# A change to a kernel

A Trainium2 kernel in Tile. Each change is traced through the code before it is run; then its result is given, and at the end why.

## The inputs

From the reference program:

~~~python
D_MODEL = 1024
BATCH = 1
SEQ = 2048
DEPTH = 1
GRID_W = 64
CTX_LEN = 256
N_MIXERS = 3
MIX_SHORTCONV = 0
MIX_HYENA = 1
MIX_ATTN = 2
CONV_W = 3
EPS = 1e-6
HY_ORDER = 2
HY_EMB = 33
HY_BANDS = (HY_EMB - 1) // 2
HY_FILTER_HIDDEN = 64
HY_FAST_DECAY = 0.3
HY_SLOW_DECAY = 1.5
HY_TARGET = 1e-2
HEAD_DIM = 128
N_Q_HEADS = D_MODEL // HEAD_DIM
N_KV_HEADS = 2
Q_PER_KV = N_Q_HEADS // N_KV_HEADS
AXIS_DIM = HEAD_DIM // 2
ROPE_THETA = 10000.0
Q_BLOCK = 128
N_EXPERTS = 16
EC_CAPACITY_FACTOR = 2
D_EXPERT = D_MODEL
kernel_name = "hybrid_conv_hyena_gqa_ec_moe_dit"
_drawn_inputs = setup_inputs
def setup_inputs(seed: int = 0) -> dict:
    key = jax.random.key(seed)
    ks = iter(jax.random.split(key, 40))
    D, F = D_MODEL, D_EXPERT
    nA, nB, nC = (len(_layers_of(k)) for k in range(N_MIXERS))
    QKV = (N_Q_HEADS + 2 * N_KV_HEADS) * HEAD_DIM
    def nrm(shape, s):
        return jax.random.normal(next(ks), shape, jnp.float32) * s
    return {
        "x": nrm((BATCH, SEQ, D), 1.0),
        "c": nrm((BATCH, D), 1.0),
        "ctx": nrm((BATCH, CTX_LEN, D), 1.0),
        "c_ctx": nrm((D,), 1.0),
        "ada_w": nrm((DEPTH, D, 6 * D), 0.5 * D ** -0.5),
        "ada_b": nrm((DEPTH, 6 * D), 0.01),
        "norm_g": 1.0 + nrm((DEPTH, 2, D), 0.02),
        "sc_w_in": nrm((nA, D, 3 * D), D ** -0.5),
        "sc_conv": nrm((nA, CONV_W, D), CONV_W ** -0.5),
        "sc_w_out": nrm((nA, D, D), D ** -0.5),
        "hy_w_in": nrm((nB, D, (HY_ORDER + 1) * D), D ** -0.5),
        "hy_conv": nrm((nB, CONV_W, (HY_ORDER + 1) * D), CONV_W ** -0.5),
        "hy_f_w1": nrm((nB, HY_EMB, HY_FILTER_HIDDEN), HY_EMB ** -0.5),
        "hy_f_b1": nrm((nB, HY_FILTER_HIDDEN), 0.02),
        "hy_f_w2": nrm((nB, HY_FILTER_HIDDEN, HY_FILTER_HIDDEN), HY_FILTER_HIDDEN ** -0.5),
        "hy_f_b2": nrm((nB, HY_FILTER_HIDDEN), 0.02),
        "hy_f_w3": nrm((nB, HY_FILTER_HIDDEN, 2 * HY_ORDER * D), HY_FILTER_HIDDEN ** -0.5),
        "hy_sin_freq": 1.0 + nrm((nB, HY_FILTER_HIDDEN), 0.02),
        "hy_skip": nrm((nB, HY_ORDER, D), 1.0),
        "hy_w_out": nrm((nB, D, D), D ** -0.5),
        "at_w_qkv": nrm((nC, D, QKV), D ** -0.5),
        "at_q_g": 1.0 + nrm((nC, HEAD_DIM), 0.02),
        "at_k_g": 1.0 + nrm((nC, HEAD_DIM), 0.02),
        "at_w_o": nrm((nC, N_Q_HEADS * HEAD_DIM, D), (N_Q_HEADS * HEAD_DIM) ** -0.5),
        "moe_router": nrm((DEPTH, D, N_EXPERTS), D ** -0.5),
        "moe_w_gate": nrm((DEPTH, N_EXPERTS, D, F), D ** -0.5),
        "moe_w_up": nrm((DEPTH, N_EXPERTS, D, F), D ** -0.5),
        "moe_w_down": nrm((DEPTH, N_EXPERTS, F, D), F ** -0.5),
    }
def setup_inputs(seed=0):
    import zlib
    import numpy as np
    out = dict(_drawn_inputs(seed))
    spreads = {}
    factors = {'ada_b': 3.664, 'norm_g': 4.03}
    for name, (base, spread) in spreads.items():
        noise = np.random.default_rng([zlib.crc32(name.encode()), seed]).standard_normal(out[name].shape)
        drawn = base * np.exp(spread * noise) if base else spread * noise
        out[name] = jnp.asarray(drawn.astype(out[name].dtype))
    for name, factor in factors.items():
        out[name] = (out[name] * factor).astype(out[name].dtype)
    return out
~~~

## The kernel

This version passes the check below. Parts that the changes do not touch are left out, as marked.

~~~python
from contextlib import ExitStack
import concourse.bass as bass
import concourse.tile as tile
from concourse import mybir
from concourse._compat import with_exitstack
F32 = mybir.dt.float32
F32R = mybir.dt.float32r
BF = mybir.dt.bfloat16
I32 = mybir.dt.int32
U16 = mybir.dt.uint16
AF = mybir.ActivationFunctionType
ALU = mybir.AluOpType
AX = mybir.AxisListType
PSUM = bass.MemoryType.PSUM
P = 128
D = 1024
L = 2048
E = 16
CAP = 256
KD = D // P
NB = L // P
# ... lines 22 to 33 left out
N_GROUP = 7
AHEAD = 4
def dram(src, offset, ap):
    return bass.AP(tensor=src.tensor, offset=src.offset + offset, ap=ap)
@with_exitstack
def block_kernel(ctx: ExitStack, tc, x, c, ada_w, ada_b, norm_g, w_in, conv, w_out, router, wg, wu, wd, out):
    nc = tc.nc
    ctx.enter_context(tc.manual_schedule())
    consts = ctx.enter_context(tc.tile_pool(name="consts", bufs=1))
# ... lines 43 to 45 left out
    small = ctx.enter_context(tc.tile_pool(name="small", bufs=2))
    n_raw, n_split = 3, 8
    vscr = tc.dram_tile([P, KD, L], F32, name="vscr")
    hscr = tc.dram_tile([L, D], F32, name="hscr")
    hhalf = tc.dram_tile([L, 2, D], U16, name="hhalf")
    fscr = tc.dram_tile([N_GROUP, KD // 2, P, QT], F32, name="fscr")
    rows = tc.dram_tile([3, D], F32, name="rows")
# ... lines 53 to 61 left out
    def row_cols(name, parts, eng=nc.sync):
# ... lines 63 to 65 left out
        for src, offset, n in parts:
            eng.dma_start(t[r:r + n], dram(src, offset, [[P, n], [1, P]]))
# ... lines 68 to 78 left out
    nc.vector.tensor_scalar(s_col, s_col, 1.0, None, op0=ALU.add)
# ... lines 80 to 83 left out
    g2b = consts.tile([P, D], F32, name="g2b")
# ... lines 85 to 93 left out
    def constants(scratch):
        before = consts.tile([P, P], BF, name="before")
        nc.vector.tensor_scalar(before, jp, 0.0, None, op0=ALU.is_gt)
# ... lines 97 to 112 left out
        same, _ = group_of("same", 3, E - 1, [[1, E], [0, 8]])
# ... lines 114 to 118 left out
        mult = consts.tile([P, 5], F32, name="mult")
        nc.gpsimd.iota(mult, pattern=[[4, 5]], base=1, channel_multiplier=0, allow_small_or_imprecise_dtypes=True)
        nc.vector.tensor_scalar(mult, mult, repf, None, op0=ALU.add)
        stepq = consts.tile([P, N_FEW[0] + N_FEW[1], 3], F32, name="stepq")
        biasq = consts.tile([P, N_FEW[0] + N_FEW[1], 2], F32, name="biasq")
        for i in range(N_FEW[0] + N_FEW[1]):
# ... lines 125 to 128 left out
            nc.gpsimd.tensor_scalar(biasq[:, i], mult[:, 3:5], -st, 0.5 * unit, op0=ALU.mult, op1=ALU.add)
# ... lines 130 to 139 left out
            nc.gpsimd.memset(step[:, i:i + 1], st)
            for j in range(2):
                nc.gpsimd.memset(bias[:, i, j:j + 1], 0.5 * (float(1 << LOW) if i < N_HI else 1.0) - (j + 2) * st)
        need = consts.tile([P, 3], F32, name="need")
        nc.gpsimd.memset(need[:, 0:1], float(CAP))
        nc.gpsimd.memset(need[:, 1:3], float(2 * CAP - L))
        zero1 = consts.tile([P, 4], F32, name="zero1")
        nc.gpsimd.memset(zero1, 0.0)
        cnts = [consts.tile([P, 4], F32R, name=f"cnt{i}") for i in range(2)]
        zero1 = zero1[:, 0:1]
        aux = consts.tile([P, E, NB, 5], BF, name="aux")
        nc.gpsimd.iota(aux[:, :, :, 0], pattern=[[0, E], [0, NB]], base=0, channel_multiplier=1,
                       allow_small_or_imprecise_dtypes=True)
        nc.gpsimd.iota(aux[:, :, :, 1], pattern=[[0, E], [1, NB]], base=0, channel_multiplier=0,
                       allow_small_or_imprecise_dtypes=True)
        quick = sameq, rep, stepq, biasq, needq
        return before, ones_b, tri, slot_r, step, bias, need, zero1, cnts, aux, same, quick
    pieces, n_load, n_high, n_done = [], 6, 6, 6
    ws_of = {}
# ... lines 159 to 167 stand in the diff
        if more and more[1] % (n_raw + 2) < 2:
            t = more[0].tile([P] + shape, F32, name="raw", tag="raw", bufs=2)
        else:
            t = wpool.tile([P] + shape, F32, name="raw", tag="raw", bufs=n_raw)
        if more:
            more[1] += 1
# ... lines 174 to 179 stand in the diff
            load_piece(n_load)
            n_load += 1
    def split_high(i):
        nonlocal n_high
        while n_high <= min(i, len(pieces) - 1):
            load_to(n_high)
            t = wpool.tile([P, 2] + pieces[n_high][3], F32R, name="ws", tag="ws", bufs=n_split)
            nc.scalar.activation(t[:, 0], raws[n_high], AF.Copy)
            ws_of[n_high] = t
            n_high += 1
    def split_low(i, eng=None, part=0, n=1):
        nonlocal n_done
        split_high(i)
        t, raw = ws_of[i], raws[i]
        w = pieces[i][3][-1] // n
        s = slice(part * w, (part + 1) * w)
# ... lines 196 to 201 stand in the diff
        while n_done <= min(i, len(pieces) - 1):
            split_low(n_done, eng)
    r_of_last = []
# ... lines 205 to 211 stand in the diff
    w_o = [add_piece(w_out, k * P * D, [[D, P], [1, D]], [D]) for k in range(KD)]
    w_moe = {}
    def add_moe(m, e, h):
        for kk in range(KD // 2):
            for mm_ in (m if isinstance(m, tuple) else (m,)):
                w_moe[mm_, e, h, kk] = add_piece((wg, wu, wd)[mm_], (e * D + 2 * kk * P) * D + h * QT,
                                                 [[D, P], [P * D, 2], [1, QT]], [2, QT])
    for e in range(E + 1):
        for h in range(2):
            if e < E:
                add_moe((0, 1), e, h)
            if e:
                add_moe(2, e - 1, h)
    def rstd_of(src, junk, eng=None):
        ss = small.tile([P, 2], F32, name="ss", tag="ss", bufs=4)
        if eng:
            eng.scalar_tensor_tensor(junk, src, 1.0, src, op0=ALU.mult, op1=ALU.mult, accum_out=ss[:, 0:1])
        else:
            nc.scalar.activation(junk, src, AF.Square, accum_out=ss[:, 0:1])
        nc.gpsimd.tensor_scalar(ss[:, 1:2], ss[:, 0:1], 1.0 / D, EPS, op0=ALU.mult, op1=ALU.add)
# ... lines 232 to 234 left out
    def keys_of(tile_, pS, low):
        n = pS.shape[1]
# ... lines 237 to 243 left out
    def small_tile(name, bufs=2, n=1, dt=F32):
# ... lines 245 to 251 left out
    def search_few(scratch, keys, work):
        sameq, rep, stepq, biasq, needq = quick
        n = keys.shape[2]
        found = []
        for part in range(2):
            key = keys[:, 0]
            if part:
                nc.vector.scalar_tensor_tensor(key, key, found[0], keys[:, 1], op0=ALU.add, op1=ALU.add)
# ... lines 260 to 262 left out
            for i in range(N_FEW[part]):
# ... lines 264 to 266 left out
                for j in (3, 4, 0, 1, 2):
                    hit = scratch(j, n)
                    if j < 3:
                        nc.vector.scalar_tensor_tensor(hit, key, neg, stepq[:, it, j:j + 1].to_broadcast([P, n]),
                                                       op0=ALU.add, op1=ALU.is_ge, accum_out=cnt[:, j:j + 1])
# ... lines 272 to 281 left out
                if not last:
                    nbase = small_tile("nbase", n=2)
                    nc.vector.tensor_scalar(nbase, biasq[:, it + 1], neg, None, op0=ALU.add)
# ... lines 285 to 287 left out
                if not last:
                    nb = small_tile("nb", n=2)
                    nc.vector.scalar_tensor_tensor(nb, hd[:, 20:21].to_broadcast([P, 2]), -st, nbase, op0=ALU.mult,
                                                   op1=ALU.add)
                nn = small_tile("neg", 4)
                nc.vector.tensor_scalar(nn, hd[:, 20:21], -st, neg, op0=ALU.mult, op1=ALU.add)
                neg = nn
            found.append(neg)
# ... lines 296 to 302 left out
    with tc.tile_pool(name="mix", bufs=1) as mix, ExitStack() as ctx_mixd:
        def b4(name, shape=[P, D]):
            return mix.tile(shape, F32, name=name, tag="b4", bufs=4)
        def hl_tile(shape, dt=F32R, name="hl"):
            return mix.tile(shape, dt, name=name, tag="hl", bufs=18)
        def big_tile(shape, dt=F32R, name="ws"):
            return wpool.tile(shape, dt, name=name, tag="ws", bufs=n_split)
        chan = ExitStack()
        cvp = chan.enter_context(tc.tile_pool(name="chan", bufs=1))
        def wide(name, shape=[P, 2 * QT + 4], dt=F32):
            return cvp.tile(shape, dt, name=name, tag="wide", bufs=6)
        def m2(name, n=QT, dt=F32):
            return wide(name, [P, n], dt)
        def junk_tile():
            return m2("junk", D, BF)
        carry = mix.tile([P, KD, 3], F32, name="carry")
        mix.tile([P, 24], F32, name="mixpad")
        nc.gpsimd.memset(carry, 0.0)
        hl, xq = {}, {}
        def load_x(q, b0=0, b1=4):
            xq.setdefault(q, [])
            pair_ = None
            for b in range(b0, b1):
                if q == 1:
                    pair_ = big_tile([P, 2, D], F32, "xt") if b % 2 == 0 else pair_
                    t = pair_[:, b % 2]
                else:
                    t = b4("xt")
                nc.sync.dma_start(t, x[0, q * QT + b * P:q * QT + (b + 1) * P, :])
                xq[q].append(t)
        def norm_x(q, b, eng=None, r=None):
            t = xq[q][b]
            r = r or rstd_of(t, junk_tile())
            if eng is nc.scalar:
# ... lines 337 to 344 left out
        def scale_x(q, k):
            pt, full = pt_hl.pop((q, k)), m2("full")
            t = hl[q, k] = hl_tile([P, 2, QT])
# ... lines 348 to 357 left out
        def load_ada_cols(g):
            k0, n = groups[g]
            ada_t[g] = []
            for r in range(0, KD, 2):
                t = hl_tile([P, 2, 2, n * P], F32)
                ada_t[g].append(t)
                for j in range(2):
                    nc.sync.dma_start(t[:, j], dram(ada_w, (r + j) * P * 6 * D + k0 * P,
                                                    [[6 * D, P], [D, 2], [1, n * P]]))
        def ada_row(g, r):
            return ada_t[g][r // 2][:, r % 2].rearrange("p h c -> p (h c)")
        def ada_cols(g, r0, r1):
            for r in range(r0, r1):
# ... lines 371 to 376 left out
                else:
                    nc.vector.scalar_tensor_tensor(ada_a[g], ada_row(g, r), s_col[:, r:r + 1], ada_a[g],
                                                   op0=ALU.mult, op1=ALU.add)
            if r1 == KD:
                ada_t.pop(g)
# ... lines 382 to 391 left out
        def ada_sum(g):
            ada_mm(g, ada_a.pop(g), ones_f[:, 0:1])
        def ada_fix(g, j):
# ... lines 395 to 398 left out
            if j == groups[g][1] - 1:
                pcols.pop(g)
# ... lines 401 to 408 left out
        def in_out(ps, q, ct):
# ... lines 410 to 414 left out
            u = m2("u", QT + 3)
            nc.gpsimd.tensor_copy(u[:, 0:2], carry[:, ct, 0:2])
            nc.vector.tensor_mul(u[:, 2:2 + QT], cs, pv)
            if last:
                nc.gpsimd.memset(u[:, QT + 2:QT + 3], 0.0)
            y = m2("y", QT + 1)
            nc.scalar.activation(y[:, 0:n], u[:, 1:1 + n], AF.Copy, scale=cw[1][:, ct:ct + 1])
            nc.vector.scalar_tensor_tensor(y[:, 0:n], u[:, 0:n], cw[0][:, ct:ct + 1], y[:, 0:n],
                                           op0=ALU.mult, op1=ALU.add)
            nc.vector.scalar_tensor_tensor(y[:, 0:n], u[:, 2:2 + n], cw[2][:, ct:ct + 1], y[:, 0:n],
                                           op0=ALU.mult, op1=ALU.add)
            nc.vector.tensor_mul(y[:, 1:n], y[:, 1:n], pb[:, 0:n - 1])
            t0 = q * QT
            if q:
                nc.gpsimd.tensor_mul(y[:, 0:1], y[:, 0:1], carry[:, ct, 2:3])
                nc.gpsimd.dma_start(vscr[:, ct, t0 - 1:t0 - 1 + n], y[:, 0:n])
            else:
                nc.gpsimd.dma_start(vscr[:, ct, 0:n - 1], y[:, 1:n])
# ... lines 433 to 444 stand in the diff
                if k == 0:
                    ada_dst[g] = b4("dst")
                dst = ada_dst[g]
            if k == 0:
                ada_acc[g] = b4("acc")
                nc.vector.tensor_scalar(ada_acc[g], t, s_col[:, 0:1], None, op0=ALU.mult)
            else:
                nc.vector.scalar_tensor_tensor(ada_acc[g], t, s_col[:, k:k + 1], ada_acc[g], op0=ALU.mult, op1=ALU.add)
            if k == 0:
                bcast_load(dst, ada_b, g * D)
        def ada_end(g, dst):
            for h in range(2):
                pt = tp.tile([P, QT], F32, name="pt", tag="tp")
# ... lines 458 to 466 stand in the diff
            return [mm.tile([P, QT], F32, name="pm", tag="mm") for _ in range(3)]
        w_pair, w_raw = {}, {}
        def W_chan(ps_, ct):
            if ps_ == 0 and ct < 2:
                return lambda k, m: tuple(w_pair[m, k // 4][:, j, k % 4, ct * P:(ct + 1) * P] for j in range(2))
            return lambda k, m: tuple(ws_of[w_chan[ps_, ct, m]][:, j, k] for j in range(2))
        def load_w(g):
            for m in range(3):
                if g == 0:
                    w_raw[m, 0] = wpool.tile([P, 4, 2 * P], F32, name="raw", tag="raw", bufs=n_raw)
                elif g == 2:
                    w_raw[m, 1] = hl_tile([P, 4, 2 * P], F32)
                nc.sync.dma_start(w_raw[m, g // 2][:, 2 * (g % 2):2 * (g % 2) + 2],
                                  dram(w_in, 2 * g * P * 3 * D + m * D, [[3 * D, P], [3 * D * P, 2], [1, 2 * P]]))
        def part_w(g, m):
            return w_pair[m, g // 2], w_raw[m, g // 2], slice(2 * (g % 2), 2 * (g % 2) + 2)
        def high_w(g, ms=range(3)):
            for m in ms:
# ... lines 485 to 502 left out
        vrow, nr = row_cols("v_row", [(ada_b, 0, 16), (norm_g, 0, 8), (conv, 0, 24)], nc.gpsimd)
        rs = [rstd_of(xq[0][b], junk_tile(), nc.vector if b % 2 else None) for b in range(3)]
        norm_x(0, 0, nc.scalar, rs[0])
        rs.append(rstd_of(xq[0][3], junk_tile(), nc.vector))
# ... lines 507 to 513 left out
        nc.vector.scalar_tensor_tensor(A0, bsc_col, 1.0, g0_col, op0=ALU.add, op1=ALU.mult)
# ... lines 515 to 548 left out
            else:
                rs = [rstd_of(xq[1][b], junk_tile()) for b in range(4)]
                for b in range(4):
                    norm_x(1, b, None, rs[b])
            mm_pair(0, k + 1)
            if g < 2:
                load_ada_cols(g + 2)
                load_w(g + 2)
            if g == 1:
                load_x(1)
            if more_g:
                ada_sum(g + 1)
                low_w(g + 1, 0)
            else:
                in_out(pair[0], 0, 0)
                to_hl(1, 0)
            mm_pair(1, k + 1)
        to_hl(1, 1)
        to_hl(1, 2)
# ... lines 568 to 573 stand in the diff
        def full_x(q, k, dst):
            pt = pt_hl.pop((q, k))
            nc.scalar.activation(dst, pt, AF.Identity, scale=A1[:, k:k + 1], bias=sh1[:, k:k + 1])
        def save_full(q, j):
            t = hl_tile([P, 2, QT], F32, "fx")
            for h in range(2):
                turn_x(q, j + 4 * h)
                full_x(q, j + 4 * h, t[:, h])
            for h in range(2):
                nc.gpsimd.dma_start(fscr[group_of_k[q, h], j], t[:, h])
        def load_other(j):
            rows_F[j] = hl_tile([P, 2, QT], F32, "fy")
            for h in range(2):
                nc.sync.dma_start(rows_F[j][:, h], fscr[(B11, B21)[h], j])
        def save_sums(j):
            lo = rows_F.pop(j)
            hi = hl_tile([P, 2, QT], F32, "fx")
            for h in range(2):
                turn_x(3, j + 4 * h)
                full_x(3, j + 4 * h, hi[:, h])
            nc.gpsimd.dma_start(fscr[B22, j], hi[:, 1])
            t = wide("tsum", [P, 2, QT])
            nc.vector.tensor_sub(t[:, 0], hi[:, 0], lo[:, 0])
            nc.gpsimd.dma_start(fscr[T1, j], t[:, 0])
            nc.vector.tensor_sub(t[:, 1], hi[:, 1], t[:, 0])
            nc.gpsimd.dma_start(fscr[T2, j], t[:, 1])
            nc.vector.tensor_sub(hi[:, 0], hi[:, 1], hi[:, 0])
            nc.gpsimd.dma_start(fscr[T3, j], hi[:, 0])
# ... lines 602 to 613 stand in the diff
                for j in range(2):
                    grp[g, 2 * i + j] = t[:, j]
                return
            for j in range(2):
# ... lines 618 to 623 stand in the diff
        def piece_done(i):
            nonlocal n_high, n_done
# ... lines 626 to 632 stand in the diff
            t = blk[n] = hl_tile([P, 2, KD // 2, P], name="sb")
            p, h = ((b, 1), (a, 0), (b, 1), (b, 1), (a, 1), (a, 0), (b, 0))[i]
            full = raw_half(p, h)
            if i == 2:
                nc.vector.tensor_add(full, raw_half(b, 0), full)
            elif i == 3:
                nc.vector.tensor_sub(full, full, raw_half(a, 0))
            elif i == 5:
                nc.vector.tensor_sub(full, full, raw_half(b, 0))
                nc.vector.tensor_sub(raw_half(b, 0), raw_half(a, 1), raw_half(b, 1))
            nc.scalar.activation(t[:, 0], full, AF.Copy)
            nc.vector.tensor_sub(t[:, 1], full, t[:, 0].bitcast(F32))
            if i > 4:
                piece_done(p)
        def product(o, n, first):
            t, g = blk.pop(n), n % N_GROUP
            for j in range(KD // 2):
                r = grp[g, j]
                last = j == KD // 2 - 1
# ... lines 652 to 658 stand in the diff
            o = v[:, 2:2 + 2 * QT]
            nc.vector.tensor_mul(o, c[:, 2:2 + 2 * QT], o)
            nc.gpsimd.tensor_copy(v[:, 0:2], carry[:, ct, 0:2])
            nc.gpsimd.memset(v[:, 2 * QT + 2:2 * QT + 3], 0.0)
            n = 2 * QT + 1
            nc.scalar.activation(c[:, 0:n], v[:, 1:1 + n], AF.Copy, scale=cw[1][:, ct:ct + 1])
        def conv_rest(ct, c, v):
            n = 2 * QT + 1
            nc.vector.scalar_tensor_tensor(c[:, 0:n], v[:, 0:n], cw[0][:, ct:ct + 1], c[:, 0:n],
# ... lines 668 to 676 stand in the diff
            n = N_GROUP * u + i
            if i in (0, 1, 2, 4):
                st[i] = mm.tile([P, QT], F32, name="pm", tag="mm")
            o = st[(0, 1, 2, 1, 4, 1, 2)[i]]
            product(o, n, i in (0, 1, 2, 4))
            if i == 1:
                st["x"] = wide("cx")
            if i == 2:
                st["y"] = wide("cy")
            x, y = st.get("x"), st.get("y")
            q0, q1 = slice(2, 2 + QT), slice(2 + QT, 2 + 2 * QT)
            if i in (1, 2, 3, 5):
                dst = {1: (x, q0), 2: (y, q1), 3: (x, q1), 5: (y, q0)}[i]
                nc.scalar.activation(dst[0][:, dst[1]], o, AF.Copy)
            elif i == 4:
                nc.vector.tensor_add(x[:, q0], x[:, q0], o)
            elif i == 6:
                nc.vector.tensor_add(y[:, q1], y[:, q1], y[:, q0])
                nc.vector.tensor_add(y[:, q0], y[:, q0], st[0])
# ... lines 696 to 719 stand in the diff
            nxt = w_chan[0, ct, 2]
            split_to(min(end_plain, nxt + (1 if q % 2 == 0 else 3)))
            if i in (x_step, x_step + 3):
                load_x(2 if i == x_step else 3)
            last_i = len(steps) - 1
            ps = new_banks()
            for k in range(KD):
                in_mm(ps, q, W_chan(0, ct), k)
                if (ct, q) == (0, 1) and k + 3 < KD:
                    to_hl(1, k + 3)
                if i in (x_step, x_step + 3) and k in (2, 3, 4, 5):
                    norm_x(2 if i == x_step else 3, k - 2)
                if i == x_step + 1 and k % 2 == 1:
                    save_full(2, k // 2)
                if i == x_step + 3 and k == 7:
                    load_other(0)
                if i in (x_step + 4, x_step + 5) and k in (1, 5):
                    j = 2 * (i - x_step - 4) + k // 4
# ... lines 738 to 753 stand in the diff
                nc.sync.dma_start(rt, dram(router, 0, [[E, P], [E * P, KD], [1, E]]))
# ... lines 755 to 770 stand in the diff
            vb_of[tb] = hl_tile([P, KD, P], F32)
            nc.sync.dma_start(vb_of[tb], vscr[:, :, tb * P:(tb + 1) * P])
        def out_split(tb):
            vb = vb_of.pop(tb)
            vh = hl_tile([P, KD, P])
            vl = hl_tile([P, KD, P])
            nc.scalar.activation(vh, vb, AF.Copy)
# ... lines 778 to 783 stand in the diff
                st = {}
            if n + AHEAD < n_steps:
# ... lines 786 to 816 stand in the diff
        chan.close()
        mixd = ctx_mixd.enter_context(tc.tile_pool(name="mixd", bufs=1, reuse_waits="tile"))
        def m2(name, n=QT, dt=F32):
            return mixd.tile([P, n], dt, name=name, tag="m2", bufs=5)
        def b4(name, shape=[P, D]):
            if name == "xt":
                return mixd.tile(shape, F32, name=name, tag="xt", bufs=3)
            return hl_tile(shape, F32, name)
        junk = mixd.tile([P, D], BF, name="junk")
        xt_of, u_of, ps_of, pl_of, hT_, ex_of, ss_of, r_of, pt_of = ({} for _ in range(9))
        def half(h):
            return slice(h * QT, (h + 1) * QT)
        def out_load_x(tb):
            xt_of[tb] = b4("xt")
            nc.sync.dma_start(xt_of[tb], x[0, tb * P:(tb + 1) * P, :])
        def out_mm(tb, k, hs=(0, 1)):
            ps = ps_of.setdefault(tb, {})
            vh, vl = vs_of[tb]
            w = ws_of[w_o[k]]
# ... lines 836 to 842 left out
        def out_res(tb, h, soon=None):
            if h == 0:
                u_of[tb] = b4("u")
                ss_of[tb] = small.tile([P, 4], F32, name="ss", tag="ss", bufs=4)
            xt, u, ss, s = xt_of[tb], u_of[tb], ss_of[tb], half(h)
            if soon:
# ... lines 849 to 852 left out
                nc.vector.tensor_mul(gA, ps_of[tb][h], g1b[:, s])
# ... lines 854 to 856 left out
            nc.vector.tensor_mul(u[:, s], ps_of[tb][h], g1b[:, s])
            nc.vector.tensor_add(xt[:, s], u[:, s], xt[:, s])
            nc.scalar.activation(junk[:, s], xt[:, s], AF.Square, accum_out=ss[:, h:h + 1])
            nc.vector.tensor_mul(u[:, s], xt[:, s], A2b[:, s])
        def out_rms(tb):
            ss = ss_of.pop(tb)
            nc.gpsimd.tensor_add(ss[:, 2:3], ss[:, 0:1], ss[:, 1:2])
            nc.gpsimd.tensor_scalar(ss[:, 3:4], ss[:, 2:3], 1.0 / D, EPS, op0=ALU.mult, op1=ALU.add)
# ... lines 865 to 871 left out
        def halves_out(tb, u, hs=slice(0, 2)):
            if hs.start == 0:
                uh_of[tb] = hl_tile([P, 2, D], U16)
            uh = uh_of[tb]
            nc.scalar.activation(uh[:, hs], u.bitcast(U16).rearrange("p (d h) -> p h d", h=2)[:, hs], AF.Copy)
            if hs.stop == 2:
                nc.sync.dma_start(hhalf[tb * P:(tb + 1) * P], uh)
                if tb < N_DMA:
                    tr_of[tb] = hl_tile([P, 2 * KD, P], U16)
                    nc.sync.dma_start_transpose(tr_of[tb], uh.rearrange("p h d -> p (h d)"))
        tr_of = {}
        def router_join(tb):
            tr = tr_of.pop(tb).rearrange("p (h k) t -> p h (k t)", h=2)
            full = hl_tile([P, KD, P], F32)
# ... lines 886 to 888 left out
            hi, lo = hT_[tb] = hl_tile([P, KD, P]), hl_tile([P, KD, P])
# ... lines 890 to 895 left out
        def out_h2(tb):
            xt, u = xt_of.pop(tb), u_of.pop(tb)
            for s in (half(0), half(1)):
                nc.vector.scalar_tensor_tensor(u[:, s], u[:, s], r_of[tb][0], sh2b[:, s], op0=ALU.mult, op1=ALU.add)
# ... lines 900 to 902 left out
        def router_t_high(tb, g):
            u = u_of[tb]
            if g == 0:
                hT_[tb] = hl_tile([P, KD, P]), hl_tile([P, KD, P])
# ... lines 907 to 910 left out
        def router_t_low(tb, g):
            s = slice(4 * g, 4 * g + 4)
            nc.vector.tensor_sub(hT_[tb][1][:, s], pt_of.pop((tb, g)), hT_[tb][0][:, s].bitcast(F32))
# ... lines 914 to 932 left out
        def router_four(b0):
# ... lines 934 to 943 left out
            nc.vector.tensor_reduce(sm[:, 4:8], ex, axis=AX.X, op=ALU.add)
# ... lines 945 to 958 left out
        def router_sm(tb):
            pl = pl_of.pop(tb)
            sm = small.tile([P, 3], F32, name="sm", tag="sm", bufs=4)
            lg = small.tile([P, E], F32, name="lg", tag="lg", bufs=2)
            r = r_of.pop(tb)[1]
# ... lines 964 to 976 left out
        def router_gate(tb):
            a, ex = affh[:, tb // 8, :, tb % 8], ex_of.pop(tb)
# ... lines 979 to 983 left out
        def shift_logits():
            st = b4("st")
            for g in range(2):
                pt = tp.tile([P, 4, P], F32, name="pt", tag="tp")
                for j in range(4):
                    nc.tensor.transpose(pt[:, j], sh2b[:, (4 * g + j) * P:(4 * g + j + 1) * P], identf)
# ... lines 990 to 1011 left out
                router_sm(tb - 2)
                router_gate(tb - 2)
            if k in (4, 5) and tb >= N_DMA:
                router_t(tb, k - 4)
            joins = k == 5 and 1 <= tb < N_DMA + 1
            if k == 5 and tb + 2 < NB:
                out_split(tb + 2)
            if joins:
                parts = router_join(tb - 1)
            if k == 5:
                out_h2(tb)
            if joins:
                router_low(tb - 1, parts)
            if k == 7:
                if tb >= N_DMA:
                    router_mm(tb)
                halves_out(tb, u_last[0])
        for tb in range(NB - 1):
            if tb + 2 < NB:
# ... lines 1031 to 1036 stand in the diff
                elif k == 3:
                    shift_logits()
                elif k == 5:
                    out_split(1)
        tb = NB - 1
        out_load_x(tb)
        for k in range(KD):
            out_mm(tb, k, (0,))
            behind(tb - 1, k)
        for k in range(KD):
            out_mm(tb, k, (1,))
            if k == 0:
                out_res(tb, 0)
                router_sum(tb - 1)
                router_sm(tb - 1)
                router_gate(tb - 1)
            if k == 4:
                gA, xA = m2("gA"), m2("xA")
                nc.vector.tensor_mul(gA, g1b[:, half(1)], A2b[:, half(1)])
                nc.vector.tensor_mul(xA, xt_of[tb][:, half(1)], A2b[:, half(1)])
# ... lines 1057 to 1069 left out
        def spare(it):
            if it < 4:
                s = slice(it * CAP, (it + 1) * CAP)
                nc.vector.scalar_tensor_tensor(u[:, s], u[:, s], r, sh2b[:, s], op0=ALU.mult, op1=ALU.add)
# ... lines 1074 to 1084 left out
    def search(key, base, unit, n):
        neg, nb = zero1, bias[:, base]
        for i in range(n):
            st = unit * 4.0 ** (n - 1 - i)
            cnt = cnts[i % 2]
            for j in range(3):
                hit = route.tile([P, CAP], BF, name="hit", tag="hit", bufs=3)
                if j == 0:
                    nc.vector.scalar_tensor_tensor(hit, key, neg, step[:, base + i:base + i + 1].to_broadcast([P, CAP]),
                                                   op0=ALU.add, op1=ALU.is_ge, accum_out=cnt[:, 0:1])
# ... lines 1095 to 1097 left out
            if i + 1 < n:
                nbase = small_tile("nbase2", n=2)
                nc.vector.tensor_scalar(nbase, bias[:, base + i + 1], neg, None, op0=ALU.add)
# ... lines 1101 to 1107 left out
            nc.vector.tensor_scalar(nn, hd[:, 3:4], -st, neg, op0=ALU.mult, op1=ALU.add)
            if i + 1 < n:
                nb = small_tile("nb2", n=2)
                nc.vector.scalar_tensor_tensor(nb, hd[:, 3:4].to_broadcast([P, 2]), -st, nbase, op0=ALU.mult,
                                               op1=ALU.add)
# ... lines 1113 to 1115 left out
    def slots(e0, n, T, name):
# ... lines 1117 to 1119 left out
        slot = route.tile([P, n, NB], F32, name="slot" + name, bufs=1)
# ... lines 1121 to 1125 left out
        rows = min(4, n) * 2 * NB
        cols = [ge[:, 4 * g:4 * g + min(4, n)].rearrange("p e m b -> p (e m b)") for g in range(max(1, n // 4))]
        pcount = tp.tile([rows, len(cols)], F32, name="pcount", tag="tp")
        for g, t in enumerate(cols):
            nc.tensor.matmul(pcount[:, g:g + 1], t, ones_b, start=(g == 0), stop=True, skip_group_check=True)
        count = route.tile([rows, len(cols)], BF, name="count" + name, bufs=1)
        nc.vector.tensor_copy(count, pcount)
        nc.vector.tensor_tensor(blk(slot), af, Tb, op=ALU.is_lt)
        yield
        prefix = tp.tile([P, n, 2, NB], F32, name="prefix", tag="tp")
        for g, t in enumerate(cols):
            o = prefix[:, 4 * g:4 * g + min(4, n)].rearrange("p e m b -> p (e m b)")
            nc.tensor.matmul(o, before, t, start=(g == 0), stop=False, skip_group_check=True)
            nc.tensor.matmul(o, count[:, g:g + 1].to_broadcast([rows, P]), tri[0:rows, 0:rows], start=False, stop=True,
# ... lines 1140 to 1142 left out
        nc.vector.scalar_tensor_tensor(slot, slot, float(2 * L), place[:, :, 0], op0=ALU.mult, op1=ALU.add)
# ... lines 1144 to 1149 left out
        nc.vector.scalar_tensor_tensor(row, mask[:, :, :, 1], float(-P), slot, op0=ALU.mult, op1=ALU.add)
# ... lines 1151 to 1155 left out
    def search_all():
# ... lines 1157 to 1161 left out
        nc.vector.scalar_tensor_tensor(keys[:, 0], keys[:, 0], t_hi, keys[:, 1], op0=ALU.add, op1=ALU.add)
# ... lines 1163 to 1167 left out
    moe = ctx.enter_context(tc.tile_pool(name="moe", bufs=1, reuse_waits="tile"))
# ... lines 1169 to 1181 left out
    def pick(e):
        oh, ax = oh_of.pop(e)
# ... lines 1184 to 1189 left out
        nc.vector.scalar_tensor_tensor(idx, pk[:, :, 1], float(P), pk[:, :, 0], op0=ALU.mult, op1=ALU.add)
        xs_of[e] = []
        for s in range(2):
            if e:
                xs, src = moe.tile([P, 2 * D], U16, name="xs", tag="xs", bufs=2), hhalf.rearrange("t h d -> t (h d)")
            else:
                xs, src = moe.tile([P, D], F32, name="xs", tag="xs", bufs=2), hscr
            nc.gpsimd.indirect_dma_start(
                out=xs, out_offset=None, in_=src,
                in_offset=bass.IndirectOffsetOnAxis(ap=idx[:, s:s + 1], axis=0))
            xs_of[e].append(xs)
        gate = small.tile([P, 2], F32, name="gate", tag="gate", bufs=4)
        nc.vector.tensor_add(gate, pk[:, :, 2], pk[:, :, 3])
        nc.vector.tensor_add(gate, gate, pk[:, :, 4])
        idx_of[e], gate_of[e] = idx, gate
# ... lines 1205 to 1221 left out
    def join(e, s):
        tr = tr_of.pop((e, s)).rearrange("p (h k) t -> p h (k t)", h=2)
# ... lines 1224 to 1231 left out
    def gate_up(e, fh, between=lambda k: None):
# ... lines 1233 to 1236 left out
        for kk in range(KD // 2):
            for j in range(2):
# ... lines 1239 to 1242 left out
                while n_done <= min(n, len(pieces) - 1):
# ... lines 1244 to 1266 left out
    def index_parts(parts):
        ixs = small_tile("tbits", n=3, dt=I32)
        for i, (s, c0, n) in enumerate(parts):
            ix = ix_of[s, c0] = ixs[:, i:i + 1]
            nc.vector.tensor_scalar(ix, idx_of[E - 1][:, s:s + 1], float(D // n), float(c0 // n), op0=ALU.mult,
                                    op1=ALU.add)
    def scatter_part(s, c0, n):
# ... lines 1274 to 1276 left out
        st = nc.gpsimd.indirect_dma_start(
            out=out.rearrange("b t (c d) -> (b t c) d", d=n), out_offset=bass.IndirectOffsetOnAxis(ap=ix, axis=0),
            in_=ot_of[E - 1][s][:, c0:c0 + n], in_offset=None, compute_op=ALU.add)
        for b in parts_of_last:
            tc.declare_no_dep(st.ins, b.ins, reason="an expert's rows are distinct")
        parts_of_last.append(st)
    def last_down(ps, product):
        ots = ot_of[E - 1]
        def finish(s, o, c0, n):
            nc.vector.scalar_tensor_tensor(ots[s][:, c0:c0 + n], o, gate_of[E - 1][:, s:s + 1], g2b[:, c0:c0 + n],
# ... lines 1287 to 1301 left out
    def down(e, dh, between=lambda kk: None):
# ... lines 1303 to 1309 left out
        for kk in range(KD // 2):
            between(kk)
            split_to(w_moe[2, e, dh, kk] + n_split - 1)
# ... lines 1313 to 1319 left out
        if dh == 0:
            ot_of[e] = [moe.tile([P, D], F32, name="ot", tag="ot", bufs=3) for _ in range(2)]
        ots = ot_of[e]
        c0 = slice(dh * H, (dh + 1) * H)
        for s in range(2):
            nc.vector.scalar_tensor_tensor(ots[s][:, c0], ps[s], gate_of[e][:, s:s + 1], g2b[:, c0],
# ... lines 1326 to 1331 left out
        if dh == 1:
            for s in range(2):
                if s:
                    nc.gpsimd.memset(spacer, 0.0)
                st = nc.gpsimd.indirect_dma_start(
                    out=out_rows, out_offset=bass.IndirectOffsetOnAxis(ap=idx_of[e][:, s:s + 1], axis=0),
                    in_=ots[s], in_offset=None, compute_op=ALU.add)
                if s == 0:
                    scat[e] = st
                else:
                    tc.declare_no_dep(st.ins, scat[e].ins, reason="an expert's rows are distinct")
# ... lines 1343 to 1346 left out
    more[:] = [moe, 0]
# ... lines 1348 to 1357 left out
    split_to(first + 3)
# ... lines 1359 to 1388 left out
_INS = ["x", "c", "ada_w", "ada_b", "norm_g", "sc_w_in", "sc_conv", "sc_w_out", "moe_router",
        "moe_w_gate", "moe_w_up", "moe_w_down"]
def kernel(**inputs):
# ... lines 1392 to 1396 left out
    for name in _INS:
        a = np.ascontiguousarray(inputs[name])
        arrays[f"in_{name}_dram"] = a
        args.append(nc.dram_tensor(f"in_{name}_dram", a.shape, mybir.dt.from_np(a.dtype), kind="ExternalInput").ap())
    args.append(nc.dram_tensor("out_0_dram", (1, L, D), F32, kind="ExternalOutput").ap())
# ... lines 1402 to 1405 left out
~~~

## The check

Each version is built for the chip and then run in the instruction-level simulator with its race detector on. The run must end, and the outputs must be finite and agree with the reference within bounds. A version can fail by a data race, a semaphore race, a deadlock, NaN or inf, wrong values, a read of memory that it has not written, or a refusal by the build. The simulator fills memory that was never written with NaN and refuses most reads of bytes that still belong to an earlier tile. Tile gives a tile its slot at its first write; tiles of one tag take their slots in the order in which the code first writes them, while other ready work may be reordered; a deadlock over slots is found when the kernel is built. The race detector takes semaphore waits and drains, with what follows from them, as order. Queue order serves between TensorE's matmuls and transposes, except in the row-tile case below; on another engine it does not order a compute instruction's write after an earlier compute instruction's read, whatever the distance. It also counts as data races, when nothing orders them, two engines on one PSUM bank and 32-partition quadrant, reads included; two matmuls from different row tiles of one tiling mode into one bank and quadrant; and two Pool instructions in which different Q7 cores both read or both write the same 16 partitions, the cores being counted from each operand's start partition. A wait on an engine's compute instruction covers its earlier compute instructions. Most reads of SBUF or PSUM bytes last written under another tensor's name are refused, padding included.

## Change 1, to the kernel above

~~~diff
--- before.py
+++ after.py
@@ -159,9 +159,9 @@
     def add_piece(src, offset, ap, shape):
         pieces.append((src, offset, ap, shape))
         return len(pieces) - 1
-    raws, more = {}, []
+    raws, more, extra = {}, [], []
     def depth():
-        return n_raw + (2 if more else 0)
+        return n_raw + (2 if more else 0) + len(extra)
     load_by = [nc.sync]
     def load_piece(i):
         src, offset, ap, shape = pieces[i]
@@ -174,6 +174,14 @@
         load_by[0].dma_start(t, dram(src, offset, ap))
         raws[i] = t
     load_end = [6]
+    def load_here(t):
+        nonlocal n_load
+        i = n_load
+        src, offset, ap, shape = pieces[i]
+        nc.sync.dma_start(t, dram(src, offset, ap))
+        raws[i] = t
+        extra.append(i)
+        n_load += 1
     def load_to(i):
         nonlocal n_load
         while n_load <= min(i, len(pieces) - 1, load_end[0] - 1):
@@ -196,6 +204,8 @@
         (eng or nc.vector).tensor_sub(t[:, 1, ..., s], raw[..., s], t[:, 0, ..., s].bitcast(F32))
         if part == n - 1:
             raws.pop(i)
+            if i in extra:
+                extra.remove(i)
             n_done += 1
             load_to(i + depth())
     def split_to(i, eng=None):
@@ -205,7 +215,7 @@
     w_chan = {}
     units = []
     for c in range(0, KD, 2):
-        units += [((0, c), (0, c + 1)), ((1, c), (2, c)), ((1, c + 1), (2, c + 1))]
+        units += [((1, c), (2, c)), ((1, c + 1), (2, c + 1)), ((0, c), (0, c + 1))]
     for ps_, order in enumerate(([(m, ct) for ct in range(KD) for m in range(3)], [x for u in units for x in u])):
         for m, ct in order:
             w_chan[ps_, ct, m] = add_piece(w_in, m * D + ct * P, [[3 * D, P], [3 * D * P, KD], [1, P]], [KD, P])
@@ -433,12 +443,12 @@
             if not last:
                 nc.gpsimd.tensor_copy(carry[:, ct, 0:2], u[:, QT:QT + 2])
                 nc.vector.tensor_copy(carry[:, ct, 2:3], pb[:, QT - 1:QT])
-        def bcast_load(dst, src, off):
-            nc.sync.dma_start(dst, dram(src, off, [[0, P], [1, D]]))
-        ada_acc, ada_in, ada_dst = {}, {}, {}
-        def ada_load(g, k):
+        def bcast_load(dst, src, off, eng=nc.sync):
+            eng.dma_start(dst, dram(src, off, [[0, P], [1, D]]))
+        ada_acc, ada_in, ada_dst, ada_g = {}, {}, {}, []
+        def ada_load(g, k, eng=nc.sync):
             ada_in[g, k] = b4("aw")
-            nc.sync.dma_start(ada_in[g, k], ada_w[0, k * P:(k + 1) * P, g * D:(g + 1) * D])
+            eng.dma_start(ada_in[g, k], ada_w[0, k * P:(k + 1) * P, g * D:(g + 1) * D])
         def ada_add(g, k, dst=None):
             t = ada_in.pop((g, k))
             if dst is None:
@@ -458,9 +468,7 @@
                 nc.tensor.matmul(pt, ones_f, ada_acc[g][:, h * QT:(h + 1) * QT], start=True, stop=True)
                 nc.vector.tensor_add(dst[:, h * QT:(h + 1) * QT], pt, dst[:, h * QT:(h + 1) * QT])
             if g == 4:
-                gt = b4("gt")
-                bcast_load(gt, norm_g, D)
-                nc.vector.scalar_tensor_tensor(dst, dst, 1.0, gt, op0=ALU.add, op1=ALU.mult)
+                nc.vector.scalar_tensor_tensor(dst, dst, 1.0, ada_g.pop(), op0=ALU.add, op1=ALU.mult)
             if g < 5:
                 nc.gpsimd.dma_start(rows[g - 2:g - 1], dst[0:1])
         def new_banks():
@@ -568,6 +576,18 @@
         load_end[0] = len(pieces)
         load_to(n_done + n_raw - 1)
         pend = (pair[1], 0, 1)
+        def ada_step(g, t):
+            if t == KD + 1:
+                ada_end(g, ada_dst[g])
+            if 0 < t <= KD:
+                ada_add(g, t - 1)
+            if (g, t) == (4, KD):
+                ada_g.append(b4("gt"))
+                bcast_load(ada_g[0], norm_g, D, nc.gpsimd)
+            if t == 0:
+                ada_load(g, 0, nc.gpsimd)
+            if t + 1 < KD:
+                ada_load(g, t + 1, nc.gpsimd)
         T4, B11, T1, T2, B21, T3, B22 = range(N_GROUP)
         group_of_k = {(2, 0): B11, (2, 1): B21, (3, 1): B22}
         rows_F = {}
@@ -602,12 +622,19 @@
             nc.vector.tensor_sub(lo[:, 1], lo[:, 1], t[:, 1])
             nc.gpsimd.dma_start(fscr[T4, j], lo[:, 1])
         grp, full_of = {}, {}
-        def load_full(g, i):
+        halves = [(T4, 0), (T4, 1), (B11, 0), (B11, 1), (T1, 0), (T1, 1), (B21, 0), (B21, 1), (T3, 0), (T3, 1),
+                  (T2, 0), (T2, 1), (B22, 0), (B22, 1)]
+        in_big = [(T4, 0), (T4, 1), (B11, 0), (B11, 1), (T1, 0), (T2, 0), (T2, 1), (B22, 0)]
+        def load_full(s):
+            if s >= len(halves):
+                return
+            g, i = halves[s]
             full_of[g, i] = b4("fu", [P, 2, QT])
             nc.sync.dma_start(full_of[g, i], fscr[g, 2 * i:2 * i + 2].rearrange("j p t -> p j t"))
-        def split_full(g, i):
+        def split_full(s):
+            g, i = halves[s]
             f = full_of.pop((g, i))
-            if g <= T2:
+            if (g, i) in in_big:
                 t = big_tile([P, 2, 2, QT], name="tg")
                 nc.scalar.activation(t[:, :, 0], f, AF.Copy)
                 nc.vector.tensor_sub(t[:, :, 1], f, t[:, :, 0].bitcast(F32))
@@ -618,6 +645,9 @@
                 t = grp[g, 2 * i + j] = hl_tile([P, 2, QT], name="tg")
                 nc.scalar.activation(t[:, 0], f[:, j], AF.Copy)
                 nc.vector.tensor_sub(t[:, 1], f[:, j], t[:, 0].bitcast(F32))
+        def refill(s):
+            split_full(s)
+            load_full(s + 4)
         blk = {}
         def raw_half(i, h):
             return raws[i][:, 4 * h:4 * h + 4]
@@ -626,7 +656,7 @@
             raws.pop(i)
             n_high = n_done = i + 1
             load_to(i + depth())
-        first_s = w_chan[1, 0, 0]
+        first_s = w_chan[1, 0, 1]
         def make_block(n):
             u, i = divmod(n, N_GROUP)
             a, b = first_s + 2 * u, first_s + 2 * u + 1
@@ -652,7 +682,7 @@
                 nc.tensor.matmul(o, t[:, 0, j], r[:, 0], start=(first and j == 0), stop=False, skip_group_check=True)
                 nc.tensor.matmul(o, t[:, 1, j], r[:, 0], start=False, stop=False, skip_group_check=True)
                 nc.tensor.matmul(o, t[:, 0, j], r[:, 1], start=False, stop=last, skip_group_check=True)
-        gates, later = {}, {}
+        convs, later = {}, {}
         def at(n, f):
             later.setdefault(n, []).append(f)
         def conv_start(ct, c, v):
@@ -668,9 +698,10 @@
                                            op0=ALU.mult, op1=ALU.add)
             nc.vector.scalar_tensor_tensor(c[:, 0:n], v[:, 2:2 + n], cw[2][:, ct:ct + 1], c[:, 0:n],
                                            op0=ALU.mult, op1=ALU.add)
-        def conv_gate(ct, c):
+        def conv_gate(ct, gate):
             n = 2 * QT + 1
-            nc.vector.tensor_mul(c[:, 1:n], c[:, 1:n], gates.pop(ct)[:, 2:2 + n - 1])
+            c = convs.pop(ct)
+            nc.vector.tensor_mul(c[:, 1:n], c[:, 1:n], gate[:, 2:2 + n - 1])
             nc.gpsimd.tensor_mul(c[:, 0:1], c[:, 0:1], carry[:, ct, 2:3])
             nc.gpsimd.dma_start(vscr[:, ct, L - n:L], c[:, 0:n])
         def unit_step(u, i, st):
@@ -696,24 +727,27 @@
                 nc.vector.tensor_add(x[:, q1], x[:, q1], o)
                 (m, ct), (_, ct2) = units[u]
                 if m == 0:
-                    gates[ct], gates[ct2] = x, y
+                    at(n + 1, lambda: conv_gate(ct, x))
+                    at(n + 2, lambda: conv_gate(ct2, y))
                 else:
+                    convs[ct] = x
                     at(n + 1, lambda: conv_start(ct, x, y))
                     at(n + 2, lambda: conv_rest(ct, x, y))
-                    at(n + 3, lambda: conv_gate(ct, x))
         end_plain = w_chan[0, KD - 1, 2]
         steps = [(ct, q) for ct in range(KD) for q in range(2) if q or ct > 1]
         todo, ready = [(5, k) for k in range(KD)], []
-        x_step = 5
+        x_step, done = 5, False
         for i, (ct, q) in enumerate(steps):
             in_out(*pend)
             if i == 5:
                 for t in cnts:
                     nc.vector.tensor_copy(t, zero1.to_broadcast([P, 4]))
+            if done:
+                ada_end(5, g2b)
+            done = False
             for g, k in ready:
                 ada_add(g, k, g2b)
-                if k == KD - 1:
-                    ada_end(g, g2b)
+                done = k == KD - 1
             ready, todo = todo[:2], todo[2:]
             for g, k in ready:
                 ada_load(g, k)
@@ -738,16 +772,21 @@
                     save_sums(j)
                     if j < 3:
                         load_other(j + 1)
-                if i == last_i - 1 and k == 7:
+                if 1 <= i - x_step - 5 <= 3 and k % 2 == 1:
+                    ada_step(3, 4 * (i - x_step - 6) + k // 2)
+                if i == last_i - 2 and k == 7:
                     for s in range(4):
-                        load_full(s // 2, s % 2)
+                        load_full(s)
+                if i == last_i - 1:
+                    if k in (1, 2, 4, 5, 7):
+                        refill((1, 2, 4, 5, 7).index(k))
+                    if k in (3, 6):
+                        make_block((3, 6).index(k))
                 if i == last_i:
-                    if k in (1, 3, 5, 6):
-                        make_block((1, 3, 5, 6).index(k))
-                    if k in (1, 2, 4, 6, 7):
-                        s = (1, 2, 4, 6, 7).index(k)
-                        split_full(s // 2, s % 2)
-                        load_full((s + 4) // 2, s % 2)
+                    if k in (1, 2, 3, 6, 7):
+                        refill(5 + (1, 2, 3, 6, 7).index(k))
+                    if k in (4, 5):
+                        make_block(k - 2)
             pend = (ps, q, ct)
             if i == 3:
                 before, ones_b, tri, slot_r, step, bias, need, zero1, cnts, aux, same, quick = constants(m2)
@@ -755,16 +794,9 @@
                 nc.scalar.activation(rts[:, :, 0], rt, AF.Copy)
                 nc.vector.tensor_sub(rts[:, :, 1], rt, rts[:, :, 0].bitcast(F32))
         at(0, lambda: in_out(*pend))
-        for s in range(5, 2 * N_GROUP):
-            n = (0, 0, 1, 1, 2, 2, 3, 4, 4)[s - 5]
-            def refill(g=s // 2, i=s % 2):
-                split_full(g, i)
-                if 2 * g + i + 4 < 2 * N_GROUP:
-                    load_full((2 * g + i + 4) // 2, i)
-            at(n, refill)
-        todo = [(g, k) for g in (2, 3, 4) for k in range(KD)]
+        for n in range(4):
+            at(n, lambda s=10 + n: refill(s))
         n_steps = N_GROUP * len(units)
-        ready, fin = [], []
         st = {}
         bc = {}
         def out_load(tb):
@@ -778,6 +810,7 @@
             nc.vector.tensor_sub(vl, vb, vh.bitcast(F32))
             vs_of[tb] = vh, vl
         vb_of, vs_of = {}, {}
+        W_LOADS, W_SPLITS = (3, 2), {3: 0, 1: 2, 0: 3}
         for n in range(n_steps):
             u, i = divmod(n, N_GROUP)
             if i == 0:
@@ -786,31 +819,29 @@
                 make_block(n + AHEAD)
             for f in later.pop(n, []):
                 f()
-            if n >= 5 and n % 3 == 2:
-                for g in fin:
-                    ada_end(g, ada_dst[g])
-                fin = []
-                for g, k in ready:
-                    ada_add(g, k)
-                    if k == KD - 1:
-                        fin = [g]
-                ready, todo = todo[:1], todo[1:]
-                for g, k in ready:
-                    ada_load(g, k)
+            if n >= 6 and n % 4 == 2:
+                t = n // 4 - 1
+                if t < KD + 2:
+                    ada_step(2, t)
+                if t >= KD:
+                    ada_step(4, t - KD)
             unit_step(u, i, st)
             left = n_steps - 1 - n
-            if left < 5:
-                split_to(w_o[(1, 3, 5, 6, 7)[4 - left]])
+            if left == 5:
+                for g, name in ((2, "g1b"), (4, "A2b"), (3, "sh2b")):
+                    bc[g] = b4(name)
+                    nc.gpsimd.dma_start(bc[g], bass.AP(tensor=rows.tensor, offset=rows.offset + (g - 2) * D, ap=[[0, P], [1, D]]))
             if left == 4:
                 out_load(0)
-            if left == 2:
+            if left in W_LOADS:
+                load_here(hl_tile([P, D], F32, "wr"))
+            if left in W_SPLITS:
+                split_to(w_o[W_SPLITS[left]])
+            if left == 1:
                 out_split(0)
-            if left == 1:
                 out_load(1)
-                for g, name in ((2, "g1b"), (4, "A2b"), (3, "sh2b")):
-                    bc[g] = b4(name)
-                    nc.sync.dma_start(bc[g], bass.AP(tensor=rows.tensor, offset=rows.offset + (g - 2) * D, ap=[[0, P], [1, D]]))
         g1b, A2b, sh2b = bc[2], bc[4], bc[3]
+        split_to(w_o[5])
         for n in sorted(later):
             for f in later[n]:
                 f()
@@ -1031,6 +1062,7 @@
                 out_load(tb + 2)
             out_load_x(tb)
             for k in range(KD):
+                split_to(w_o[min(k + 5, KD - 1)])
                 out_mm(tb, k)
                 if tb:
                     behind(tb - 1, k)
~~~

### Trace

1. The hunks, in order.
 - `load_here`, `extra` and `depth()` allow weight pieces to be loaded into a caller's tile.
 - `units` order becomes (1,c)(2,c); (1,c+1)(2,c+1); (0,c)(0,c+1).
 - `bcast_load` and `ada_load` take an engine, and `ada_g` holds the norm row.
 - `ada_step` replaces the ready/fin lists, in tag `b4` (bufs 4).
 - `halves`, `in_big` and `refill` reorder the group loads over tags `b4`, `ws` and `hl`.
 - `first_s` and `convs` follow the unit order.
 - The plain loop gets `ada_step(3, …)`, earlier `load_full`, and `make_block` one step earlier.
 - The unit loop gets refills 10..13, ada steps 2 and 4, an earlier `bc`, `load_here` and W_SPLITS.
 - The output loop gets `split_to(w_o[min(k + 5, KD - 1)])`.

2. Unit order. The first piece added is (m=1, ct=0), so `first_s = w_chan[1, 0, 1]` is the first index. Is a convolution gated before it exists? For c=0, unit 0 sets `convs[0]` at n=6, with start at 7 and rest at 8. Unit 1 does the same for channel 1 at 13, 14 and 15. Unit 2 ends at n=20 and gates at 21 and 22. Both lambdas capture locals of one `unit_step` call. Tag `wide` has 6 slots: the x of units 0 and 1 plus x and y of unit 2 make 4, and the next x comes at i=1 after the first gate. The last gates run in `for n in sorted(later)`. This closes.

3. Weight loads at the end, with w_o numbered 0..7. The last `make_block` is at left=4. Its `piece_done(b)` makes n_done=0 and loads 0, 1, 2.
 - left=3: `load_here` takes 3, extra has 1, and `split_to(0)` gives `load_to(0+4)`, so piece 4 goes into raw.
 - left=2: `load_here` takes 5.
 - left=1: the splits of 1 and 2 load 6 and 7. Raw holds 4, 6, 7, which is three.
 - left=0: 3 is split and leaves `extra`.
 - After the loop, 4 and 5 are split, and piece 8 takes the raw slot that 4 freed.
 The output loop reaches 5, 6, 7 at k=0, 1, 2. No index is skipped.

4. Tag `ws`, 8 slots. `in_big` lists eight halves. At step (7,0) three pieces of channel 7 are live and refills 0..4 add five, which makes 8. Halves 10, 11 and 12 come at n=0, 1, 2, after the plain matmuls. At the end T4 frees two after left=6 and B11 two after left=5, before `w_o[0]` at left=3. This closes.

5. Tag `hl`, 18 slots. At step 12 hl[0,*] and hl[1,*] make 16, and two blocks make 18. At step 13 the eight slots of hl[0,*] take refills 5, 6, 7 (six tiles) and blocks 2, 3. The four tiles of k=6, 7 take slots of hl[1,0..3], whose matmuls are earlier. In the unit loop 12 group tiles and 5 blocks make 17. At left=4 `out_load(0)` follows the last product of T1, which frees more. Enough.

6. Tag `b4`, 4 slots, is now shared by `ada_step(3, …)` and the "fu" tiles. `steps` has 1+1+12=14 entries, so last_i=13. `1 <= i - x_step - 5 <= 3` gives i=11, 12, 13 with t=0..11. At i=11:
 - k=1, t=0: aw0 and aw1 are loaded.
 - k=3, t=1: acc and dst are created, and aw2 goes into aw0's slot.
 - k=5, t=2: aw3.
 - k=7, t=3: add of aw2, load of aw4.
 Live now are aw3, aw4, acc and dst, so all four are taken. The earlier user xq[3] had its last `turn_x` at i=10.

7. In the same k=7, after `ada_step`, the loop `for s in range(4): load_full(s)` asks for four more `b4` tiles. Is there a way out? Requests on the tag are served in code order: fu0, fu1, fu2, fu3, then at i=12 aw5 (k=1), fu4 (k=1), fu5 (k=2), aw6 (k=3), fu6 (k=4), aw7 (k=5), fu7 (k=5). So aw6 is the eighth request. acc and dst stay until t=9 at i=13.

8. Releases in code order at i=12:
 - k=1: add of aw3 (1), refill 0 (2).
 - k=2: refill 1 (3).
 - k=3: add of aw4 (4).
 - k=4: refill 2 (5).
 - k=5: add of aw5 (6), refill 3 (7).
 Up to there each finds its tile: fu0 by release 1, fu1 by 2, fu2 by 3, fu3 by 4, aw5 by 5, fu4 by 6, fu5 by 7.

9. At k=7 the code issues `ada_step(3, 7)` before `refill(4)`. `ada_add(3, 6)` is a VectorE `scalar_tensor_tensor` reading aw6, which needs an eighth release. The next release in code order is that add itself. The one behind it is refill 4, whose last read is a VectorE `tensor_sub` after the add on the same queue. The Trainium skill's PSUM page states that the VectorE queue is strict FIFO, so in the written order the add waits for aw6 and aw6 waits for the add or for what stands behind it.

10. Could the build move `refill(4)`'s subtraction before the add? It would be ready, as fu4 has a slot and its ScalarE copy can run. That would free a slot, and the same inversion recurs at i=13 k=1 between `add(3,7)` with aw7 and refill 5. However, `tc.manual_schedule()` is entered at the top of the kernel, and no printed line allows a VectorE instruction to pass another. The way out rests on reordering that the code does not show.

11. The rest of `b4`. `ada_step(2, 0)` begins at n=6, after refill 13 at n=3. At n=42 `ada_end(2)` precedes `ada_add(4, 0)`, and the gt row follows the last add of group 4. `bc` at n=78 follows `ada_end(4)` at n=74, whose `rows` write precedes the read of the same DRAM tile. The moved DMAs use the Pool queue without cast, which is legal.

12. Weighing. Weight indices, units, `ws` and `hl` close. The `b4` tag is overcommitted by four loads while two accumulating tiles hold two slots, and in written order the eighth request waits for itself. The likeliest first failure is a slot deadlock at build; reordering of ready VectorE work is the one thing that could avert it.

Verdict before the run: it deadlocks (chance of passing: 44 in 100).

### Result

The version deadlocked.

~~~text
DeadlockException: Deadlock detected!
Tile aw_2367 (needed by I-2368, InstDMACopy from kernel.py::451) is waiting for a slot of tag 'b4' of pool 'mix' (bufs=4); all of that tag's slots are held by acc_2245, dst_2244, fu_2341, fu_2355.
If the tiles on a line above must be live at the same time, raise bufs= for their tag or give some of them another tag.
  line 1434, in kernel: with tile.TileContext(nc) as tc:
~~~

## Trying a fix

Step 9 found this fault. The two `fu` tiles beside `acc_2245` and `dst_2244` match fu4 and fu5, so `aw_2367`, loaded in `ada_load`, is likely aw6, the eighth request. Group 3's `aw` tiles must leave `b4` (bufs=4).

~~~diff
--- before.py
+++ after.py
@@ -448,5 +448,5 @@
         ada_acc, ada_in, ada_dst, ada_g = {}, {}, {}, []
         def ada_load(g, k, eng=nc.sync):
-            ada_in[g, k] = b4("aw")
+            ada_in[g, k] = wide("aw", [P, D]) if g == 3 else b4("aw")
             eng.dma_start(ada_in[g, k], ada_w[0, k * P:(k + 1) * P, g * D:(g + 1) * D])
         def ada_add(g, k, dst=None):
~~~

With `acc` and `dst` live, `b4` leaves two slots for `fu`; half s then needs only the release of half s-2, which stands before its own split. The `aw` tiles fit a `wide` slot, D against 2 * QT + 4 columns, so no space is added. At most two of the six are taken, before `cx` exists. The risks are left-out lines of `in_out` that hold many `wide` tiles, and hidden faults elsewhere in this long change. Chance of passing: 77 in 100.

The patched version passed the check.

The run confirms that giving group 3's `aw` tiles slots of `wide` cures the deadlock; it does not show how many tiles the left-out lines of `in_out` hold, and the patched version was not run on a chip. "must leave `b4`" is too strong: a higher `bufs`, space permitting, would serve too. Every moved step stays. The `aw` tiles take up to two `wide` slots, and while `acc` and `dst` are live each `fu` half from 2 on waits for the split of the half two before it.

## Why change 1 failed

Tile serves the slots of a tag in the order in which the code first writes its tiles. A request can therefore be served only when nothing that its release needs waits, by data, by a slot or by an engine's queue, for the request's own write or for the reader of the requested tile. In the kernel before the change, groups 2, 3 and 4 took their steps under `n >= 5`, after the last group refill at n=4, so their two long-lived tiles never shared `b4` with the `fu` tiles.

On a chip. The build stops while the instructions are being ordered, so no program exists and nothing reaches a chip.

The trace in hindsight. The real cause was reached: the deciding steps 6 to 9 hold, and the holders in the message are those that step 8's order leaves. Step 3 is inexact in one place: the last `piece_done(b)` loads only piece 2, since pieces 0 and 1 were loaded by the two calls before it; its later counts stand.

Step 10 left open whether the subtraction of `refill(4)` might be moved before the add. The first result settles it: the build found no such order. That step rested on `tc.manual_schedule()` and on what no printed line shows, so it was a guess in the right direction, and a chance of 44 in 100 gave the way out much weight. Its remark that the inversion would recur at i=13 also recounts correctly. Steps 2 to 5 and 11 named no second fault, and the patched version's pass showed none.

To carry over. When work with long-lived tiles is moved into a stretch where another stream takes slots of the same tag, list requests and releases in written order and check that the release which serves each request does not wait, through data or, under `tc.manual_schedule()`, an engine's queue, for that request's own write or its reader.
